# A change to a kernel

A Trainium2 kernel in Tile. Each change is traced through the code before it is run; then its result is given, and at the end why.

## The inputs

From the reference program:

~~~python
D_MODEL = 2048
BATCH = 1
SEQ = 256
DEPTH = 1
N_MEM = 256
HG_HEADS = 16
HG_KDIM = 128
HG_VDIM = 128
D_HG = HG_HEADS * HG_KDIM
D_HG_V = HG_HEADS * HG_VDIM
M2_HEADS = 32
M2_HEADDIM = 64
D_M2 = M2_HEADS * M2_HEADDIM
M2_GROUPS = 8
M2_DSTATE = 128
M2_CONV = 4
D_XBC = D_M2 + 2 * M2_GROUPS * M2_DSTATE
CHUNK = 64
XA_HEADS = 4
XA_HEADDIM = D_MODEL // XA_HEADS
D_FF = 5632
FFN_CONV = 3
NORM_EPS = 1e-6
M2_NORM_EPS = 1e-5
LB_FLOOR = 1e-30
IN_SPLITS = (D_HG, D_HG, D_HG_V, D_HG_V, D_M2, D_XBC, M2_HEADS, D_MODEL, D_MODEL)
N_IN = D_HG + D_HG + D_HG_V + D_HG_V + D_M2 + D_XBC + M2_HEADS + D_MODEL + D_MODEL
kernel_name = "hybrid_hgrn2_mamba2_gated_xattn_convglu"
_drawn_inputs = setup_inputs
def setup_inputs(seed: int = 0) -> dict:
    key = jax.random.key(seed)
    ks = jax.random.split(key, 32)
    L = DEPTH
    f32 = jnp.float32
    def nrm(k, shape, scale):
        return jax.random.normal(k, shape, f32) * scale
    dt0 = jnp.exp(jax.random.uniform(ks[8], (L, M2_HEADS), f32) * (math.log(0.1) - math.log(0.001))
                  + math.log(0.001))
    return {
        "x": nrm(ks[0], (BATCH, SEQ, D_MODEL), 1.0),
        "mem": nrm(ks[1], (BATCH, N_MEM, D_MODEL), 1.0),
        "mix_norm_g": 1.0 + nrm(ks[2], (L, D_MODEL), 0.02),
        "w_in": nrm(ks[3], (L, D_MODEL, N_IN), D_MODEL ** -0.5),
        "hg_lb_logits": 1.0 + nrm(ks[4], (L, D_HG), 0.3),
        "hg_norm_g": 1.0 + nrm(ks[5], (L, D_HG_V), 0.02),
        "m2_conv_w": nrm(ks[6], (L, M2_CONV, D_XBC), M2_CONV ** -0.5),
        "m2_conv_b": nrm(ks[7], (L, D_XBC), 0.02),
        "m2_dt_bias": dt0 + jnp.log(-jnp.expm1(-dt0)),
        "m2_A_log": jnp.log(jax.random.uniform(ks[9], (L, M2_HEADS), f32, 1.0, 16.0)),
        "m2_D": 1.0 + nrm(ks[10], (L, M2_HEADS), 0.1),
        "m2_norm_g": 1.0 + nrm(ks[11], (L, D_M2), 0.02),
        "w_branch_hg": nrm(ks[12], (L, D_HG_V, D_MODEL), D_HG_V ** -0.5),
        "w_branch_m2": nrm(ks[13], (L, D_M2, D_MODEL), D_M2 ** -0.5),
        "w_out": nrm(ks[14], (L, D_MODEL, D_MODEL), D_MODEL ** -0.5),
        "mem_norm_g": 1.0 + nrm(ks[15], (D_MODEL,), 0.02),
        "xa_norm_g": 1.0 + nrm(ks[16], (L, D_MODEL), 0.02),
        "xa_wq": nrm(ks[17], (L, D_MODEL, D_MODEL), D_MODEL ** -0.5),
        "xa_wkv": nrm(ks[18], (L, D_MODEL, 2 * D_MODEL), D_MODEL ** -0.5),
        "xa_wo": nrm(ks[19], (L, D_MODEL, D_MODEL), D_MODEL ** -0.5),
        "ffn_norm_g": 1.0 + nrm(ks[20], (L, D_MODEL), 0.02),
        "ffn_w_up": nrm(ks[21], (L, D_MODEL, 2 * D_FF), D_MODEL ** -0.5),
        "ffn_conv_w": nrm(ks[22], (L, FFN_CONV, D_FF), FFN_CONV ** -0.5),
        "ffn_conv_b": nrm(ks[23], (L, D_FF), 0.02),
        "ffn_w_down": nrm(ks[24], (L, D_FF, D_MODEL), D_FF ** -0.5),
        "final_norm_g": 1.0 + nrm(ks[25], (D_MODEL,), 0.02),
    }
def setup_inputs(seed=0):
    import zlib
    import numpy as np
    out = dict(_drawn_inputs(seed))
    spreads = {}
    factors = {'hg_norm_g': 5.746,
     'm2_conv_b': 4.096,
     'm2_norm_g': 6.069,
     'mem_norm_g': 8.0,
     'xa_norm_g': 8.0,
     'ffn_norm_g': 4.325,
     'ffn_conv_b': 6.233,
     'final_norm_g': 2.725}
    for name, (base, spread) in spreads.items():
        noise = np.random.default_rng([zlib.crc32(name.encode()), seed]).standard_normal(out[name].shape)
        drawn = base * np.exp(spread * noise) if base else spread * noise
        out[name] = __import__('jax').numpy.asarray(drawn.astype(out[name].dtype))
    for name, factor in factors.items():
        out[name] = (out[name] * factor).astype(out[name].dtype)
    return out
~~~

## The kernel

This version passes the check below. Parts that the changes do not touch are left out, as marked.

~~~python
from contextlib import ExitStack
import numpy as np
import concourse.bass as bass
import concourse.tile as tile
from concourse import mybir
from concourse._compat import with_exitstack
F32 = mybir.dt.float32
F32R = mybir.dt.float32r
I32 = mybir.dt.int32
U8 = mybir.dt.uint8
AF = mybir.ActivationFunctionType
ALU = mybir.AluOpType
AX = mybir.AxisListType
PSUM = bass.MemoryType.PSUM
DRAM = bass.MemoryType.DRAM
P = 128
T = 256
D = 2048
KD = D // P
FF = 5632
KF = FF // P
HEADS = 16
GROUPS = 8
EPS = 1e-6
M2_EPS = 1e-5
LN2 = 0.6931471805599453
LEVELS = (1, 2, 4, 8, 16, 32, 64)
PCOLS = {}
# ... lines 29 to 34 left out
NPAR = _off
SMALL = 5
B = 32
NS = 6
NST = 7
def down_steps(half):
    rest = list(range(NST, KF // 2))
    if half:
        rest = rest[-4:] + rest[:-4]
    steps = []
    for s, ordinary in enumerate((3, 2, 1, 2, 1, 1, 1) if half else (2, 2, 2, 2, 2, 2, 1)):
        steps += [(False, rest.pop(0)) for _ in range(ordinary)] + [(True, s)]
    return steps + [(False, k) for k in rest]
MASKW = SMALL * B
CONSTW = P + T + P + B
@with_exitstack
def hybrid_trunk(ctx, tc, xT, memT, par, cst, msk, w_k0, w_ka, w_va, w_hg, w_hv, w_ghg, w_bhg, w_dt,
                 w_m2, w_gm2, w_bm2, w_out, w_q, w_o, w_up, w_dn, fin_g, outT):
    nc = tc.nc
    V, S, G, PE = nc.vector, nc.scalar, nc.gpsimd, nc.tensor
    cp = ctx.enter_context(tc.tile_pool(name="cp", bufs=1))
    dp = ctx.enter_context(tc.tile_pool(name="dp", bufs=1, space=DRAM))
    big = ctx.enter_context(tc.tile_pool(name="big", bufs=1))
    wp = ctx.enter_context(tc.tile_pool(name="wp", bufs=3))
    pj = ctx.enter_context(tc.tile_pool(name="pj", bufs=4, space=PSUM))
    pl = ctx.enter_context(tc.tile_pool(name="pl", bufs=2, space=PSUM))
    pm_ = ctx.enter_context(tc.tile_pool(name="pmisc", bufs=2, space=PSUM))
    pin = []
    def mm(*args, **kwargs):
        ins = PE.matmul(*args, **kwargs)
        if pin:
            tc.keep_in_program_order(ins)
    order = [w_ka[n] for n in range(KD - NS)]
    for h in range(HEADS):
        if h % 4 == 0:
            order += [w_hv[h // 4, i] for i in range(4)]
        order += [w_hg[h, i] for i in range(3)]
    order += [w_dt[0]] + [w_m2[0, i] for i in range(6)]
    for c in range(4):
        order += [w_ghg[c, i] for i in range(4)] + [w_bhg[c, i] for i in range(4)]
    for g in range(1, GROUPS):
        order += [w_m2[g, i] for i in range(6)]
    NF = 2
    order += [w_gm2[c, i] for c in range(NF) for i in range(4)]
    for c in range(4):
        order += [w_bm2[c, i] for i in range(4)]
# ... lines 81 to 90 left out
    AHEAD = 2
    WB = 5
    ready = []
    state = {"issued": 0, "used": 0}
    def halves(w, c, d, table=None):
# ... lines 96 to 98 left out
        if c == a:
            hi = wp.tile([P, 1024], F32R, name="hi", bufs=WB)
            lo = wp.tile([P, 1024], F32R, name="lo", bufs=WB)
# ... lines 102 to 109 left out
        V.tensor_tensor(out=lo[:, c - a:d - a], in0=raw[:, c:d],
                        in1=hi[:, c - a:d - a].bitcast(F32), op=ALU.subtract)
    def fetch(pool=wp, name="raw", bufs=3):
        src = order[state["issued"]]
        state["issued"] += 1
        w = (pool.tile([P, 2048], F32, name=name, bufs=bufs), src.shape[1], [])
        return src, w
# ... lines 117 to 129 left out
    def seven_forms(raw):
        b11, b22, b12, b21 = [raw[:, 512 * i:512 * (i + 1)] for i in range(4)]
        forms = []
        def both(c, d):
            hi = wp.tile([P, 1024], F32R, name="hi", bufs=WB)
            lo = wp.tile([P, 1024], F32R, name="lo", bufs=WB)
            S.copy(out=hi[:, 0:d - c], in_=raw[:, c:d])
            V.tensor_tensor(out=lo[:, 0:d - c], in0=raw[:, c:d], in1=hi[:, 0:d - c].bitcast(F32),
                            op=ALU.subtract)
            forms.extend((hi[:, i:i + 512], lo[:, i:i + 512]) for i in range(0, d - c, 512))
        V.tensor_tensor(out=b12, in0=b12, in1=b22, op=ALU.add)
        both(0, 1024)
        both(1024, 2048)
        V.tensor_tensor(out=b11, in0=b11, in1=b12, op=ALU.add)
        V.tensor_tensor(out=b22, in0=b11, in1=b22, op=ALU.subtract)
        V.tensor_tensor(out=b21, in0=b11, in1=b21, op=ALU.add)
# ... lines 146 to 148 left out
    background = []
    def step():
        pin.append(True)
        for gen in list(background):
            if next(gen, False) is False:
                background.remove(gen)
        pin.pop()
    def drain():
        while background:
            step()
    def pause(n):
        for _ in range(n):
            yield True
    def prefetch(ahead):
        while state["issued"] < min(state["used"] + ahead, len(order)):
            issue()
    def weights():
        step()
        prefetch(1 + AHEAD)
        state["used"] += 1
        parts = ready.pop(0)
        return parts if state["used"] - 1 in sums else viewer(parts)
    def viewer(parts):
        def view(j, width):
            for a, b, hi, lo in parts:
                if a <= j * width < b:
                    o = j * width - a
                    return hi[:, o:o + width], lo[:, o:o + width]
        return view
    def hl_run(ps, parts, first, last, low_first=False):
        n = len(parts) - 1
        if low_first:
# ... lines 181 to 188 left out
        for i, (_, wl, hl) in enumerate(parts):
            mm(ps[:, 0:T], lhsT=wl, rhs=hl[:, 0:T], start=False, stop=last and i == n)
    def mm_run(ps, w, items, first, last, low_first=False):
        hl_run(ps, [(*w(j, P), hl) for j, hl in items], first, last, low_first)
    def project(hl):
        w = weights()
        ps = pj.tile([P, 512], F32, name="proj")
        mm_run(ps, w, [(k, hl[:, k, :]) for k in range(KD)], True, True, state["used"] % 2 == 0)
        return ps
    def project_tok(hl):
        ps = [pj.tile([P, 512], F32, name="proj") for _ in range(2)]
        for i in range(4):
            w = weights()
            for j in range(4):
                k = 4 * i + j
                wh, wl = w(j, 512)
                for g in range(2):
                    x1 = hl[:, k, g * P:(g + 1) * P]
                    x2 = hl[:, k, T + g * P:T + (g + 1) * P]
                    mm(ps[g], lhsT=x1, rhs=wh, start=(k == 0), stop=False)
                    mm(ps[g], lhsT=x1, rhs=wl, start=False, stop=False)
                    mm(ps[g], lhsT=x2, rhs=wh, start=False, stop=(k == KD - 1))
        return ps
    def join(pool, ps, out):
        tmp = pool.tile([P, T], F32, name="jt", bufs=2)
        S.copy(out=tmp, in_=ps[:, T:2 * T])
        V.tensor_tensor(out=out, in0=ps[:, 0:T], in1=tmp, op=ALU.add)
    def join_add(pool, ps, res, out):
        tmp = pool.tile([P, T], F32, name="jt", bufs=2)
        V.tensor_tensor(out=out, in0=ps[:, 0:T], in1=res, op=ALU.add)
        S.copy(out=tmp, in_=ps[:, T:2 * T])
        V.tensor_tensor(out=out, in0=out, in1=tmp, op=ALU.add)
    def split_scaled(dst, src, g):
        S.activation(out=dst[:, 0:T], in_=src, func=AF.Copy, scale=g)
        V.scalar_tensor_tensor(out=dst[:, T:2 * T], in0=src, scalar=g, in1=dst[:, 0:T].bitcast(F32),
                               op0=ALU.mult, op1=ALU.subtract)
    def split(dst, src):
        S.copy(out=dst[..., 0:T], in_=src)
        V.tensor_tensor(out=dst[..., T:2 * T], in0=src, in1=dst[..., 0:T].bitcast(F32), op=ALU.subtract)
    def rsqrt(out, ps, scale, eps_t):
        S.activation(out=out, in_=ps, func=AF.Ln, bias=eps_t, scale=scale)
        S.activation(out=out, in_=out, func=AF.Exp, scale=-0.5)
    def sumsq(pool, acc, src, first):
        if first:
            S.activation(out=acc, in_=src, func=AF.Square)
        else:
            sq = pool.tile([P, T], F32, name="sq", bufs=2)
            S.activation(out=sq, in_=src, func=AF.Square)
            V.tensor_tensor(out=acc, in0=acc, in1=sq, op=ALU.add)
    def row_rsqrt(pool, out, acc):
        ps = pm_.tile([P, 512], F32, name="misc")
        mm(ps[:, 0:T], lhsT=ones, rhs=acc, start=True, stop=True)
        rsqrt(out, ps[:, 0:T], 1.0 / D, eps_t)
    def col_rsqrt(out, acc):
        ps = pm_.tile([P, 512], F32, name="misc")
        for g in range(2):
            mm(ps[:, g:g + 1], lhsT=acc[:, g * P:(g + 1) * P], rhs=ones[:, 0:1],
                      start=True, stop=True)
        rsqrt(out, ps[:, 0:2], 1.0 / D, eps_t)
    s1 = big.tile([P, KD, 512], F32R, name="s1")
    s2 = big.tile([P, KD, 512], F32R, name="s2")
    par_t = cp.tile([P, NPAR], F32, name="par_t")
    cst_t = cp.tile([P, CONSTW], F32, name="cst_t")
    msk_t = cp.tile([P, MASKW], U8, name="msk_t")
    ones = cp.tile([P, P], F32, name="ones")
    eps_t = cp.tile([P, 1], F32, name="eps_t")
    eps2_t = cp.tile([P, 1], F32, name="eps2_t")
    G.memset(ones, 1.0)
    G.memset(eps_t, EPS)
    G.memset(eps2_t, M2_EPS)
    def pc(name, i=0, n=1):
        o, _ = PCOLS[name]
        return par_t[:, o + i:o + i + n]
# ... lines 262 to 265 left out
    kT_d = dp.tile([P, KD, T], F32, name="kT_d")
    h2_d = dp.tile([KD, P, T], F32, name="h2_d")
    rows_d = dp.tile([T, D], F32, name="rows_d")
    cum_d = dp.tile([32, T], F32, name="cum_d")
    r_mc = cp.tile([P, 2], F32, name="r_mc")
    with tc.tile_pool(name="st", bufs=1) as st:
        mraw = st.tile([P, KD, T], F32, name="mraw")
        xraw = big.tile([P, KD, T], F32, name="h")
        mski = st.tile([P, MASKW], I32, name="mski")
        macc = st.tile([P, T], F32, name="macc")
        xacc = st.tile([P, T], F32, name="xacc")
        r_mb = st.tile([P, T], F32, name="r_mb")
        r_xb = st.tile([P, T], F32, name="r_xb")
        nc.scalar.dma_start(out=par_t[:, 0:7 * KD], in_=par[:, 0:7 * KD])
        nc.scalar.preload_act_table_set("natural_log_exp_and_others")
        wps = pm_.tile([P, 512], F32, name="misc")
        for _ in range(8):
            mm(wps[:, 0:P], lhsT=ones, rhs=ones, start=True, stop=True)
        pss = [pj.tile([P, 512], F32, name="proj") for _ in range(4)] \
            + [pl.tile([P, 512], F32, name="lev") for _ in range(NS - 4)]
        W = NS * P
        def first_block(k, raw):
            split_scaled(s1[:, k, :], mraw[:, k, :], pc("mem_g", k))
            hi = wp.tile([P, 1024], F32R, name="hi", bufs=WB)
            lo = wp.tile([P, 1024], F32R, name="lo", bufs=WB)
            for c, d in ((0, W // 2), (W // 2, W)) if k < 2 else ((0, W),):
                S.copy(out=hi[:, c:d], in_=raw[:, c:d])
                V.tensor_tensor(out=lo[:, c:d], in0=raw[:, c:d], in1=hi[:, c:d].bitcast(F32),
                                op=ALU.subtract)
            sumsq(st, macc, mraw[:, k, :], k == 0)
            return hi, lo
        def column(n, k):
            c = slice(n * P, (n + 1) * P)
            return parts[k][0][:, c], parts[k][1][:, c], s1[:, k, :]
        parts = {}
        for kk in range(KD // 2):
            raw = st.tile([P, 2 * W], F32, name="raw0", bufs=4)
# ... lines 303 to 322 left out
        for n in range(KD):
# ... lines 324 to 339 left out
            if n >= 10:
                for k in range((n - 10) * KD // 6, (n - 9) * KD // 6):
                    u = st.tile([P, T], F32, name="u", bufs=2)
# ... lines 343 to 345 left out
            kt = st.tile([P, T], F32, name="kt", bufs=2)
# ... lines 347 to 349 left out
        V.tensor_copy(out=msk_t, in_=mski)
        lb = st.tile([P, 4, KD], F32, name="lb")
        V.tensor_tensor(out=lb[:, 0], in0=pc("lb", 0, KD), in1=pc("lb", 0, KD), op=ALU.subtract)
        S.activation(out=lb[:, 0], in_=lb[:, 0], func=AF.Exp)
        V.reciprocal(out=lb[:, 1], in_=lb[:, 0])
        V.tensor_tensor(out=lb[:, 0], in0=lb[:, 0], in1=lb[:, 1], op=ALU.mult)
        V.tensor_tensor(out=lb[:, 1], in0=lb[:, 0], in1=lb[:, 0], op=ALU.subtract)
        qsc = cp.tile([P, KD], F32, name="qsc")
        V.tensor_scalar(out=qsc, in0=lb[:, 1], scalar1=-(P ** -0.5), scalar2=P ** -0.5,
                        op0=ALU.mult, op1=ALU.add)
        V.tensor_scalar(out=lb[:, 2], in0=lb[:, 1], scalar1=1e-30, scalar2=2.0 ** 60,
                        op0=ALU.max, op1=ALU.mult)
        S.activation(out=lb[:, 3], in_=lb[:, 2], func=AF.Ln)
        lnl = cp.tile([P, KD], F32, name="lnl")
        nlnl = cp.tile([P, KD], F32, name="nlnl")
        V.tensor_scalar(out=lnl, in0=lb[:, 3], scalar1=-60.0 * LN2, scalar2=None, op0=ALU.add)
        V.tensor_scalar(out=nlnl, in0=lnl, scalar1=-1.0, scalar2=None, op0=ALU.mult)
    pm = big.tile([P, 2, D], F32, name="h")
    mx = ctx.enter_context(ExitStack())
    mp = mx.enter_context(tc.tile_pool(name="mp", bufs=1))
    ab = [mp.tile([P, 3 * P], F32, name=f"a{i}") for i in range(2)]
    for a in ab:
        G.memset(a, 0.0)
    ones_r = mp.tile([P, P], F32R, name="ones_r")
    V.tensor_copy(out=ones_r, in_=ones)
    def softplus_neg_abs(x, w, absolute=False):
        if not absolute:
            S.activation(out=w, in_=x, func=AF.Abs)
            x = w
        S.activation(out=w, in_=x, func=AF.Exp, scale=-1.0)
        S.activation(out=w, in_=w, func=AF.Ln, bias=1.0)
    def free(t, off, dims):
        return bass.AP(t.tensor, t.offset + off, [list(t.ap[0])] + [list(d) for d in dims])
    vtok = {}
    def hg_project(h):
        if h % 4 == 0:
            ps = project_tok(s2)
            v = mp.tile([P, 2, 512], F32, name="vc", bufs=2)
            for g in range(2):
                S.copy(out=v[:, g, :], in_=ps[g])
            vtok["v"] = v
        v = vtok["v"]
        kq = mp.tile([P, 2, T], F32, name="kq", bufs=2)
        zz = mp.tile([P, 2, T], F32, name="sz", bufs=2)
        ps = project(s2)
        tmp = mp.tile([P, T], F32, name="jt", bufs=2)
        S.activation(out=tmp, in_=ps[:, T:2 * T], func=AF.Copy, scale=qsc[:, h:h + 1])
        V.scalar_tensor_tensor(out=kq[:, 1, :], in0=ps[:, 0:T], scalar=qsc[:, h:h + 1], in1=tmp,
                               op0=ALU.mult, op1=ALU.add)
        ps = project(s2)
        join(mp, ps, zz[:, 0, :])
        ps = project(s2)
        join(mp, ps, zz[:, 1, :])
        return kq, zz, v
    def hg_scan(h, kq, zz, v):
        hv = (h % 4) * P
        w = mp.tile([P, 3, T], F32, name="w", bufs=1)
        S.activation(out=w[:, 0:2, :], in_=zz, func=AF.Abs)
        S.activation(out=w[:, 2, :], in_=zz[:, 0, :], func=AF.Abs, bias=nlnl[:, h:h + 1])
        softplus_neg_abs(w, w, absolute=True)
        lf = mp.tile([P, T], F32, name="lf", bufs=1)
        V.tensor_scalar(out=lf, in0=zz[:, 0, :], scalar1=lnl[:, h:h + 1], scalar2=0.0,
                        op0=ALU.max, op1=ALU.min)
        V.tensor_tensor(out=lf, in0=lf, in1=w[:, 0, :], op=ALU.subtract)
        V.tensor_tensor(out=lf, in0=lf, in1=w[:, 2, :], op=ALU.add)
        bb = mp.tile([P, 2, T], F32, name="bb", bufs=1)
        V.tensor_tensor_scan(out=bb[:, 1, :], data0=smask, data1=lf, initial=0.0,
                             op0=ALU.mult, op1=ALU.add)
        S.mul(out=bb[:, 0, :], in_=bb[:, 1, :], mul=-1.0)
        t = mp.tile([P, T], F32, name="t", bufs=1)
        V.scalar_tensor_tensor(out=t, in0=zz[:, 0, :], scalar=0.0, in1=w[:, 0, :],
                               op0=ALU.max, op1=ALU.add)
        S.activation(out=kq[:, 0, :], in_=t, func=AF.Exp, scale=-1.0)
        so = mp.tile([P, T], F32, name="ho", bufs=4)
        V.scalar_tensor_tensor(out=so, in0=zz[:, 1, :], scalar=0.0, in1=w[:, 1, :],
                               op0=ALU.min, op1=ALU.subtract)
        S.activation(out=so, in_=so, func=AF.Exp)
        ql = mp.tile([P, T // B, B + B // 2], F32, name="ql", bufs=1)
        q1 = ql[:, :, B:B + B // 2]
        S.copy(out=ql[:, :, 0:B], in_=kq[:, 1, :].rearrange("p (b t) -> p b t", t=B))
        S.activation(out=q1, in_=free(lf, 1, [(B, T // B), (2, B // 2)]), func=AF.Exp)
        e = [mp.tile([P, 3, T], F32, name=f"e{j}", bufs=1) for j in range(2)]
        lev = {hw: e[i // 3][:, i % 3, :] for i, hw in enumerate(LEVELS[1:])}
# ... lines 433 to 440 left out
        ec = mp.tile([P, T], F32, name="ec", bufs=1)
        S.activation(out=ec[:, 0:P], in_=bb[:, 0, 0:P], func=AF.Exp, bias=bb[:, 1, P - 1:P])
        S.activation(out=ec[:, P:T], in_=bb[:, 1, P:T], func=AF.Exp)
        yield True
        V.tensor_tensor(out=q1, in0=q1, in1=free(kq, T + 1, [(B, T // B), (2, B // 2)]), op=ALU.mult)
# ... lines 446 to 451 left out
        V.tensor_tensor(out=ecv, in0=ecv, in1=free(kq, 0, [(T + P, 2), (1, P)]), op=ALU.mult)
        yield from pause(2)
        a = ab[h % 2]
        lp = pl.tile([P, 512], F32, name="lev")
        ep = pl.tile([P, 512], F32, name="lev")
# ... lines 457 to 481 left out
        S.copy(out=a[:, P:2 * P], in_=ep[:, 0:P])
        sm = mp.tile([P, 2, B], F32, name="sm", bufs=1)
        l0 = lp[:, 0:2 * W1].rearrange("p (g t) -> p g t", g=2)
        V.tensor_tensor(out=sm, in0=l0[:, :, 0:B], in1=free(eyeb, 0, [(0, 2), (1, B)]), op=ALU.mult)
        V.copy_predicated(out=sm[:, :, 1:B:2], mask=free(msk_t, 1, [(0, 2), (2, B // 2)]),
                          data=l0[:, :, B:W1])
# ... lines 488 to 498 left out
        for blk in range(P // B):
            rows = slice(blk * B, (blk + 1) * B)
            V.tensor_copy(out=free(a[rows, :], blk * B, [(2 * P, 2), (1, B)]), in_=sm[rows])
        gap = 3 if h + 1 < HEADS else 2
        yield from pause(gap)
        ps = pm_.tile([P, 512], F32, name="misc")
        mm(ps[:, 0:T], lhsT=v[:, 0, hv:hv + P], rhs=a[:, 0:T], start=True, stop=False)
        mm(ps[:, P:T], lhsT=v[:, 1, hv:hv + P], rhs=a[:, T:3 * P], start=False, stop=True)
        V.tensor_tensor(out=so, in0=ps[:, 0:T], in1=so, op=ALU.mult)
        sq = mp.tile([P, T], F32, name="sq", bufs=1)
        S.activation(out=sq, in_=so, func=AF.Square)
        sqs = mp.tile([P, 2 * T], F32R, name="sqs", bufs=1)
        split(sqs, sq)
        yield from pause(gap)
        ps = pm_.tile([P, 512], F32, name="misc")
        for i in range(2):
            mm(ps[:, 0:T], lhsT=ones_r, rhs=sqs[:, i * T:(i + 1) * T], start=(i == 0),
                      stop=(i == 1))
        r = mp.tile([P, T], F32, name="r", bufs=1)
        rsqrt(r, ps[:, 0:T], 1.0 / P, eps_t)
        V.scalar_tensor_tensor(out=so, in0=so, scalar=pc("hg_g", h), in1=r,
                               op0=ALU.mult, op1=ALU.mult)
        split(yh[:, h, :], so)
    yh = big.tile([P, KD, 512], F32R, name="s1")
    for h in range(HEADS):
        background.append(hg_scan(h, *hg_project(h)))
    dt_tok = cp.tile([P, 2, 32], F32, name="dt_tok")
    cum_tok = cp.tile([P, 2, 32], F32, name="cum_tok")
    def m2_dt():
        ps = project(s2)
        raw = mp.tile([P, T], F32, name="t", bufs=1)
        join(mp, ps, raw)
        V.tensor_scalar(out=raw[0:32], in0=raw[0:32], scalar1=pc("dtb")[0:32], scalar2=None,
                        op0=ALU.add)
        w = mp.tile([P, T], F32, name="lf", bufs=1)
        softplus_neg_abs(raw[0:32], w[0:32])
        V.scalar_tensor_tensor(out=raw[0:32], in0=raw[0:32], scalar=0.0, in1=w[0:32],
                               op0=ALU.max, op1=ALU.add)
        an = mp.tile([P, 1], F32, name="sq", bufs=1)
        S.activation(out=an[0:32], in_=pc("alog")[0:32], func=AF.Exp)
        V.tensor_scalar(out=w[0:32], in0=raw[0:32], scalar1=an[0:32], scalar2=-1.0,
                        op0=ALU.mult, op1=ALU.mult)
        one = mp.tile([P, T], F32, name="ec", bufs=1)
        V.memset(one[0:32], 1.0)
        cum = mp.tile([P, T], F32, name="ho", bufs=4)
        V.tensor_tensor_scan(out=cum[0:32], data0=one[0:32], data1=w[0:32], initial=0.0,
                             op0=ALU.mult, op1=ALU.add)
        nc.sync.dma_start(out=cum_d, in_=cum[0:32])
        ps = pm_.tile([P, 512], F32, name="misc")
        for g in range(2):
            PE.transpose(ps[:, 32 * g:32 * g + 32], raw[0:32, g * P:(g + 1) * P], eye[0:32, 0:32])
            PE.transpose(ps[:, 64 + 32 * g:96 + 32 * g], cum[0:32, g * P:(g + 1) * P],
                         eye[0:32, 0:32])
        V.tensor_copy(out=dt_tok, in_=ps[:, 0:64].rearrange("p (g h) -> p g h", g=2))
        V.tensor_copy(out=cum_tok, in_=ps[:, 64:128].rearrange("p (g h) -> p g h", g=2))
    def m2_chunk(g, i):
        return 2 * g + i if i < 2 else (16 + g if i == 2 else 24 + g)
    def m2_project(g):
        sz = mp.tile([P, 6, T], F32, name="sz", bufs=2)
        cb = mp.tile([P, 4, T], F32, name="vc", bufs=2)
        nc.sync.dma_start(out=cb, in_=cum_d[4 * g:4 * g + 4, :].partition_broadcast(P))
        for i in range(4):
            c = m2_chunk(g, i)
            ps = project(s2)
            raw = mp.tile([P, T], F32, name="t", bufs=1)
            join(mp, ps, raw)
            o = sz[:, i, :]
            S.activation(out=o, in_=raw, func=AF.Identity, bias=pc("m2_cb", c),
                         scale=pc("m2_cw", 4 * c + 3))
            for s in range(1, 4):
                V.scalar_tensor_tensor(out=o[:, s:T], in0=raw[:, 0:T - s],
                                       scalar=pc("m2_cw", 4 * c + 3 - s), in1=o[:, s:T],
                                       op0=ALU.mult, op1=ALU.add)
        for i in range(4, 6):
            ps = project(s2)
            join(mp, ps, sz[:, i, :])
        return sz, cb
    def m2_scan(g, sz, cb):
        S.activation(out=sz, in_=sz, func=AF.Silu)
        lm = [mp.tile([P, 2, 3 * P], F32, name=f"e{j}", bufs=1) for j in range(2)]
# ... lines 579 to 590 left out
        ps = pm_.tile([P, 512], F32, name="misc")
# ... lines 592 to 595 left out
        V.tensor_tensor(out=free(cbm, 0, own), in0=free(ps, 0, own),
                        in1=free(tri, 0, [(0, 2), (1, P)]), op=ALU.mult)
        S.copy(out=cbm[:, P:T], in_=ps[:, P:T])
# ... lines 599 to 601 left out
        tp = pl.tile([P, 512], F32, name="lev")
# ... lines 603 to 606 left out
        xd = mp.tile([P, 2, T], F32, name="bb", bufs=1)
        V.tensor_tensor(out=xd.rearrange("p q (h c) -> p q h c", c=64),
                        in0=tp.rearrange("p (q h c) -> p q h c", q=2, c=64),
                        in1=free(dt_tok, 4 * g, [(32, 2), (1, 4), (0, 64)]), op=ALU.mult)
        yield True
        yp = pm_.tile([P, 512], F32, name="misc")
# ... lines 613 to 619 left out
        y = mp.tile([P, 2, T], F32, name="kq", bufs=2)
# ... lines 621 to 623 left out
        V.tensor_tensor(out=y, in0=y, in1=sz[:, 4:6, :], op=ALU.mult)
        sq = mp.tile([P, 2, T], F32, name="bb", bufs=1)
        S.activation(out=sq, in_=y, func=AF.Square)
        V.tensor_tensor(out=sq[:, 0, :], in0=sq[:, 0, :], in1=sq[:, 1, :], op=ALU.add)
# ... lines 628 to 630 left out
        ps = pm_.tile([P, 512], F32, name="misc")
        mm(ps[:, 0:T], lhsT=ones, rhs=sq[:, 0, :], start=True, stop=True)
        r = mp.tile([P, T], F32, name="r", bufs=1)
# ... lines 634 to 638 left out
    def gate():
        ps = project_tok(s2)
        sg = mp.tile([P, 2, 512], F32, name="sz", bufs=2)
        for g in range(2):
            S.activation(out=sg[:, g, :], in_=ps[g], func=AF.Sigmoid)
        return sg
    m2_dt()
    scan = m2_scan(0, *m2_project(0))
    for c in range(4):
        sg = gate()
        if c == 3:
            background.append(scan)
        ps = project_tok(yh)
        for g in range(2):
            V.tensor_tensor(out=pm[:, g, c * 512:(c + 1) * 512], in0=ps[g], in1=sg[:, g, :], op=ALU.mult)
    ym = big.tile([P, KD, 512], F32R, name="s1")
    for g in range(1, GROUPS):
        background.append(m2_scan(g, *m2_project(g)))
    def turn(c):
        for j in range(2):
            tp = pl.tile([P, 512], F32, name="lev")
            for i in range(2):
                for g in range(2):
                    n = 4 * c + 2 * j + i
                    ins = PE.transpose(tp[:, i * T + g * P:i * T + (g + 1) * P],
                                       pm[:, g, n * P:(n + 1) * P], eye)
                    tc.keep_in_program_order(ins)
            split(mg[:, 4 * c + 2 * j:4 * c + 2 * j + 2, :], tp.rearrange("p (n t) -> p n t", n=2))
    def turn_later(c, steps):
        yield from pause(steps)
        turn(c)
    sgs = [gate() for c in range(NF)]
    for c in range(4):
        if c == 2:
            mg = big.tile([P, KD, 512], F32R, name="s2")
# ... lines 674 to 676 left out
        ps = project_tok(ym)
        sg = sgs[c]
# ... lines 679 to 688 left out
    ap = xp.enter_context(tc.tile_pool(name="ap", bufs=1))
    h1 = big.tile([P, KD, T], F32, name="h")
    u2 = big.tile([P, KD, 512], F32R, name="s1")
    acc = ap.tile([P, T], F32, name="acc", bufs=1)
    pss = [pj.tile([P, 512], F32, name="proj") for _ in range(4)]
# ... lines 694 to 699 left out
    for n in range(KD):
        if n % 2 == 0:
            xr = ap.tile([P, 2, T], F32, name="xr", bufs=2)
            nc.sync.dma_start(out=xr, in_=xT[:, n:n + 2, :])
        ps = pss[n] if n < 4 else project(mg)
# ... lines 705 to 707 left out
    r_qc = ap.tile([P, 2], F32, name="r_qc")
    col_rsqrt(r_qc, acc)
    qs_c = ap.tile([P, 2], F32, name="qs_c")
    V.tensor_scalar(out=qs_c, in0=r_qc, scalar1=512.0 ** -0.5, scalar2=None, op0=ALU.mult)
    m2s = big.tile([P, KD, 512], F32R, name="s2")
    pTs = []
    def attend(h, qT, kT):
        yield True
        prs = []
        for g in range(2):
            ps = pm_.tile([P, 512], F32, name="misc")
            hl_run(ps, [(qT[:, c, g * P:(g + 1) * P], qT[:, c, T + g * P:T + (g + 1) * P],
                         kT[:, c, :]) for c in range(4)], True, True)
            pr = ap.tile([P, T], F32, name="pr", bufs=2)
            join(ap, ps, pr)
            mxv = ap.tile([P, 4], F32, name="mxv", bufs=2)
# ... lines 724 to 732 left out
        pT = ap.tile([P, 2, 512], F32R, name="pT", bufs=4)
        for g in range(2):
            tp = pl.tile([P, 512], F32, name="lev")
# ... lines 736 to 743 left out
    def weigh(h, v):
        for c in range(4):
            cs = slice(c * P, (c + 1) * P)
            ps = pm_.tile([P, 512], F32, name="misc")
            hl_run(ps, [(v[:, 2 * m, cs], v[:, 2 * m + 1, cs], pTs[h][:, m, :]) for m in range(2)],
                   True, True)
            o = ap.tile([P, T], F32, name="o", bufs=2)
            join(ap, ps, o)
            split(oh[:, 4 * h + c, :], o)
            if c == 1:
                yield True
    for h in range(4):
        kr = ap.tile([P, 4, T], F32, name="kr", bufs=1)
        nc.sync.dma_start(out=kr, in_=kT_d[:, 4 * h:4 * h + 4, :])
        kT = ap.tile([P, 4, 512], F32R, name="kH", bufs=2)
        S.copy(out=kT[:, :, 0:T], in_=kr)
        V.tensor_tensor(out=kT[:, :, T:2 * T], in0=kr, in1=kT[:, :, 0:T].bitcast(F32),
                        op=ALU.subtract)
        qT = ap.tile([P, 4, 512], F32R, name="qT", bufs=1)
        for c in range(4):
            k = 4 * h + c
            if c % 2 == 0:
                mr = ap.tile([P, 2, T], F32, name="xr", bufs=2)
                nc.sync.dma_start(out=mr, in_=memT[:, k:k + 2, :])
            ps = project(u2)
            q = ap.tile([P, T], F32, name="o", bufs=2)
# ... lines 770 to 773 left out
    oh = big.tile([P, KD, 512], F32R, name="s1")
    for h in range(4):
        ps = project_tok(m2s)
        v = ap.tile([P, 4, 512], F32R, name="kH", bufs=2)
# ... lines 778 to 784 left out
    u3 = big.tile([P, KD, 512], F32R, name="s2")
    acc = ap.tile([P, T], F32, name="acc", bufs=1)
    for n in range(KD):
        ps = project(oh)
        join_add(ap, ps, h1[:, n, :], h1[:, n, :])
        ht = ap.tile([P, T], F32, name="o", bufs=2)
        V.transpose(out=ht, in_=h1[:, n, :])
# ... lines 792 to 794 left out
    r_f = cp.tile([P, T], F32, name="r_f")
    row_rsqrt(ap, r_f, acc)
    xp.close()
    fp = ctx.enter_context(tc.tile_pool(name="fp", bufs=1))
    ha = fp.tile([P, KF - 24, 512], F32R, name="ha")
    hb = big.tile([P, 8, 512], F32R, name="h")
    hc = big.tile([P, KD, 512], F32R, name="s1")
# ... lines 802 to 804 left out
    fu = fx.enter_context(tc.tile_pool(name="fu", bufs=1))
    h2_sq = h2_d.rearrange("n (b i) t -> i (n b) t", i=B)
    for c in range(KF):
# ... lines 808 to 812 left out
        ps = project(u3)
        g = fu.tile([P, T], F32, name="g", bufs=1)
        join(fu, ps, g)
        V.tensor_tensor(out=g, in0=g, in1=r_f, op=ALU.mult)
        gc = fu.tile([P, T], F32, name="gc", bufs=2)
        S.activation(out=gc, in_=g, func=AF.Identity, bias=pc("f_cb", c), scale=pc("f_cw", 3 * c + 2))
# ... lines 819 to 822 left out
        S.activation(out=gc, in_=gc, func=AF.Gelu)
        V.tensor_tensor(out=gc, in0=gc, in1=r_f, op=ALU.mult)
        ps = project(u3)
        up = fu.tile([P, T], F32, name="up", bufs=1)
        join(fu, ps, up)
        V.tensor_tensor(out=gc, in0=gc, in1=up, op=ALU.mult)
        split(hid[c], gc)
    fx.close()
    fd = ctx.enter_context(tc.tile_pool(name="fd", bufs=1))
    xs = big.tile([P, NST, 3, 256], F32R, name="s2")
    def inputs(k, g):
        return hid[k][:, g * P:(g + 1) * P], hid[k][:, T + g * P:T + (g + 1) * P]
    def input_forms(s):
        k = 2 * s
        tmp = fd.tile([P, 4, 512], F32, name="c")
        a, d = ha[:, k:k + 2, 0:T], ha[:, k:k + 2, T:2 * T]
        V.tensor_tensor(out=tmp[:, 0:2, 0:T], in0=a.bitcast(F32), in1=d.bitcast(F32), op=ALU.add)
# ... lines 840 to 844 left out
        S.copy(out=xs[:, s, :, 0:P], in_=three)
        V.tensor_tensor(out=xs[:, s, :, P:2 * P], in0=three, in1=xs[:, s, :, 0:P].bitcast(F32),
                        op=ALU.subtract)
        S.copy(out=ha[:, k, P:T], in_=y3)
        V.tensor_tensor(out=ha[:, k, T + P:2 * T], in0=y3, in1=ha[:, k, P:T].bitcast(F32),
                        op=ALU.subtract)
    def mm_tok(ps, x, w, start=False, stop=False):
        mm(ps, lhsT=x[0], rhs=w[0], start=start, stop=False)
        mm(ps, lhsT=x[0], rhs=w[1], start=False, stop=False)
        mm(ps, lhsT=x[1], rhs=w[0], start=False, stop=stop)
    rows = outT.rearrange("(g p) c -> p g c", p=P)
    ss = fd.tile([P, 2, 5], F32, name="ss")
    for i in range(2):
        steps = down_steps(i)
        acc = [pj.tile([P, 512], F32, name="proj") for _ in range(4)]
        own = [pl.tile([P, 512], F32, name="lev") for _ in range(2)] \
            + [pm_.tile([P, 512], F32, name="misc") for _ in range(2)]
        if i:
            acc, own = own, acc
        for j, (seven, q) in enumerate(steps):
# ... lines 865 to 867 left out
            if j == 10 * i:
                gr = fd.tile([P, 1024], F32, name="gr")
# ... lines 870 to 902 left out
            if seven and q == NST - 1:
                c = fd.tile([P, 4, 512], F32, name="c") if i == 0 else \
                    big.tile([P, 4, 512], F32, name="h")
# ... lines 906 to 910 left out
                for b in range(4):
                    hr = fd.tile([P, 512], F32, name="hr", bufs=2)
# ... lines 913 to 924 left out
    def then(ins):
        tc.keep_in_program_order(ins)
    two = wp.tile([P, 4, 512], F32, name="raw", bufs=3)
    for b, c0, c1, slot in ((0, 0, 512, 2), (1, 0, 512, 3), (2, 0, 512, 2), (3, 0, 256, 3),
# ... lines 929 to 931 left out
        then(V.tensor_tensor(out=o, in0=acc[b][:, c0:c1], in1=o,
                             op=ALU.subtract if b == 2 else ALU.add))
        then(S.activation(out=acc[b][:, c0:c1], in_=o, func=AF.Square,
                          accum_out=ss[:, g, slot:slot + 1]))
        then(V.tensor_tensor(out=two[:, b, c0:c1], in0=o, in1=gr[:, n * 512 + c0:n * 512 + c1],
                             op=ALU.mult))
        if n == 1 and (g == 0 or slot == 4):
            r = fd.tile([P, 2], F32, name="r", bufs=2)
# ... lines 940 to 955 left out
            nc.sync.dma_start(out=rows[:, g, 1536:2048], in_=y)
def _cols(w):
    k, n = w.shape
    return np.ascontiguousarray(
        w.reshape(k // P, P, n // P, P).transpose(2, 1, 0, 3)).reshape(n // P, P, k)
def _toks(w):
    k, n = w.shape
    return np.ascontiguousarray(
        w.reshape(4, k // (4 * P), P, n // 512, 512).transpose(3, 0, 2, 1, 4)
    ).reshape(n // 512, 4, P, 2048)
def _vec(v):
    return np.asarray(v).reshape(-1, P).T
def _tokens(x):
    return np.ascontiguousarray(np.asarray(x).reshape(T, KD, P).transpose(2, 1, 0))
def _layout(inp):
    f = np.float32
    w_in = inp["w_in"][0]
    cut = lambda a, n: w_in[:, a:a + n]
    hg = np.stack([_cols(cut(0, 2048)), _cols(cut(2048, 2048)), _cols(cut(6144, 2048))], 1)
    z = _cols(cut(8192, 2048)).reshape(GROUPS, 2, P, 2048)
    xs = _cols(cut(10240, 2048)).reshape(GROUPS, 2, P, 2048)
    b = _cols(cut(12288, 1024))[:, None]
    c = _cols(cut(13312, 1024))[:, None]
    dt = np.zeros((D, P), f)
    dt[:, :32] = cut(14336, 32)
# ... lines 981 to 990 left out
    par = np.zeros((P, NPAR), f)
    def put(name, a):
        o, w = PCOLS[name]
        par[:a.shape[0], o:o + w] = a
# ... lines 995 to 1009 left out
    cst = np.zeros((P, CONSTW), f)
# ... lines 1011 to 1015 left out
    cst[:, P + T + P:] = np.tile(np.eye(B, dtype=f), (P // B, 1))
    s, t = (i % B)[:, None], np.arange(B)[None, :]
    msk = np.concatenate([(s // (2 * w) == t // (2 * w)) & (s % (2 * w) < w) & (t % (2 * w) >= w)
                          for w in LEVELS[:SMALL]], 1).astype(np.int32)
    return {
        "xT": _tokens(inp["x"]), "memT": _tokens(inp["mem"]), "par": par, "cst": cst, "msk": msk,
        "w_k0": np.ascontiguousarray(k0).reshape(KD // 2, P, 2 * NS * P), "w_ka": ka[NS:], "w_va": _toks(wkv[:, D:]),
        "w_hg": hg, "w_hv": _toks(cut(4096, 2048)), "w_ghg": _toks(cut(14368, 2048)),
        "w_bhg": _toks(inp["w_branch_hg"][0]), "w_dt": _cols(dt),
        "w_m2": np.concatenate([xs, b, c, z], 1), "w_gm2": _toks(cut(16416, 2048)),
        "w_bm2": _toks(inp["w_branch_m2"][0]), "w_out": out,
        "w_q": _cols(inp["xa_wq"][0]), "w_o": _cols(inp["xa_wo"][0]),
        "w_up": np.stack([up[:KF], up[KF:]], 1),
# ... lines 1029 to 1031 left out
def kernel(**inputs):
# ... lines 1033 to 1037 left out
    for name, a in arrays.items():
        feed[f"in_{name}"] = np.ascontiguousarray(a)
        args.append(nc.dram_tensor(f"in_{name}", a.shape, mybir.dt.from_np(a.dtype),
                                   kind="ExternalInput").ap())
    out = nc.dram_tensor("out", (T, D), F32, kind="ExternalOutput").ap()
# ... lines 1043 to 1047 left out
~~~

## The check

Each version is built for the chip and then run in the instruction-level simulator with its race detector on. The run must end, and the outputs must be finite and agree with the reference within bounds. A version can fail by a data race, a semaphore race, a deadlock, NaN or inf, wrong values, a read of memory that it has not written, or a refusal by the build. The simulator fills memory that was never written with NaN and refuses most reads of bytes that still belong to an earlier tile. Tile gives a tile its slot at its first write; tiles of one tag take their slots in the order in which the code first writes them, while other ready work may be reordered; a deadlock over slots is found when the kernel is built.

## Change 1, to the kernel above

~~~diff
--- before.py
+++ after.py
@@ -48,7 +48,7 @@
 MASKW = SMALL * B
 CONSTW = P + T + P + B
 @with_exitstack
-def hybrid_trunk(ctx, tc, xT, memT, par, cst, msk, w_k0, w_ka, w_va, w_hg, w_hv, w_ghg, w_bhg, w_dt,
+def hybrid_trunk(ctx, tc, xT, memT, par, cst, msk, w_k0, w_ka, w_va, w_hg, w_hv, w_hog, w_ghg, w_bhg, w_dt,
                  w_m2, w_gm2, w_bm2, w_out, w_q, w_o, w_up, w_dn, fin_g, outT):
     nc = tc.nc
     V, S, G, PE = nc.vector, nc.scalar, nc.gpsimd, nc.tensor
@@ -65,13 +65,15 @@
         if pin:
             tc.keep_in_program_order(ins)
     order = [w_ka[n] for n in range(KD - NS)]
-    for h in range(HEADS):
-        if h % 4 == 0:
-            order += [w_hv[h // 4, i] for i in range(4)]
-        order += [w_hg[h, i] for i in range(3)]
+    order += [w_hv[0, i] for i in range(4)] + [w_hog[0, i] for i in range(4)]
+    for h in range(1, HEADS, 2):
+        order += [w_hg[h - 1 + i // 2, i % 2] for i in range(4)]
+        q = h // 4 + 1
+        tok = w_ghg[h % 4 // 2] if q == HEADS // 4 else w_hog[q] if h % 4 == 1 else w_hv[q]
+        order += [tok[i] for i in range(4)]
     order += [w_dt[0]] + [w_m2[0, i] for i in range(6)]
     for c in range(4):
-        order += [w_ghg[c, i] for i in range(4)] + [w_bhg[c, i] for i in range(4)]
+        order += [w_ghg[c, i] for i in range(4) if c >= 2] + [w_bhg[c, i] for i in range(4)]
     for g in range(1, GROUPS):
         order += [w_m2[g, i] for i in range(6)]
     NF = 2
@@ -370,8 +372,6 @@
     ab = [mp.tile([P, 3 * P], F32, name=f"a{i}") for i in range(2)]
     for a in ab:
         G.memset(a, 0.0)
-    ones_r = mp.tile([P, P], F32R, name="ones_r")
-    V.tensor_copy(out=ones_r, in_=ones)
     def softplus_neg_abs(x, w, absolute=False):
         if not absolute:
             S.activation(out=w, in_=x, func=AF.Abs)
@@ -380,38 +380,61 @@
         S.activation(out=w, in_=w, func=AF.Ln, bias=1.0)
     def free(t, off, dims):
         return bass.AP(t.tensor, t.offset + off, [list(t.ap[0])] + [list(d) for d in dims])
-    vtok = {}
+    def hg_values():
+        ps = project_tok(s2)
+        v = mp.tile([P, 2, 512], F32, name="vc", bufs=2)
+        for g in range(2):
+            S.copy(out=v[:, g, :], in_=ps[g])
+        return v
+    def hg_gates():
+        ps = project_tok(s2)
+        w = mp.tile([P, 2, 512], F32, name="sz", bufs=2)
+        sg = mp.tile([P, 2, 512], F32, name="sg", bufs=2)
+        for g in range(2):
+            S.activation(out=w[:, g, :], in_=ps[g], func=AF.Abs)
+            S.activation(out=sg[:, g, :], in_=ps[g], func=AF.Relu, scale=-1.0)
+        softplus_neg_abs(w, w, absolute=True)
+        V.tensor_tensor(out=sg, in0=sg, in1=w, op=ALU.add)
+        S.activation(out=sg, in_=sg, func=AF.Exp, scale=-1.0)
+        return sg
     def hg_project(h):
-        if h % 4 == 0:
-            ps = project_tok(s2)
-            v = mp.tile([P, 2, 512], F32, name="vc", bufs=2)
-            for g in range(2):
-                S.copy(out=v[:, g, :], in_=ps[g])
-            vtok["v"] = v
-        v = vtok["v"]
+        ps = project(s2)
         kq = mp.tile([P, 2, T], F32, name="kq", bufs=2)
-        zz = mp.tile([P, 2, T], F32, name="sz", bufs=2)
-        ps = project(s2)
         tmp = mp.tile([P, T], F32, name="jt", bufs=2)
         S.activation(out=tmp, in_=ps[:, T:2 * T], func=AF.Copy, scale=qsc[:, h:h + 1])
         V.scalar_tensor_tensor(out=kq[:, 1, :], in0=ps[:, 0:T], scalar=qsc[:, h:h + 1], in1=tmp,
                                op0=ALU.mult, op1=ALU.add)
         ps = project(s2)
+        zz = mp.tile([P, 1, T], F32, name="sz", bufs=2)
         join(mp, ps, zz[:, 0, :])
-        ps = project(s2)
-        join(mp, ps, zz[:, 1, :])
-        return kq, zz, v
-    def hg_scan(h, kq, zz, v):
-        hv = (h % 4) * P
-        w = mp.tile([P, 3, T], F32, name="w", bufs=1)
-        S.activation(out=w[:, 0:2, :], in_=zz, func=AF.Abs)
-        S.activation(out=w[:, 2, :], in_=zz[:, 0, :], func=AF.Abs, bias=nlnl[:, h:h + 1])
+        return kq, zz
+    def turned(y):
+        yq = mp.tile([P, T], F32, name="yq", bufs=1)
+        V.transpose(out=yq, in_=y)
+        yd = dp.tile([P, T], F32, name="y_d", bufs=4)
+        for b in range(P // B):
+            G.dma_start(out=yd.rearrange("(n i) (b f) -> b i n f", i=B, b=P // B)[b],
+                        in_=yq[b * B:(b + 1) * B, :].rearrange("i (n f) -> i n f", n=P // B))
+        yc = mp.tile([P, T], F32, name="yc", bufs=2)
+        G.dma_start(out=yc, in_=yd)
+        return yc
+    def split_turned(dst, yc, g):
+        y = mp.tile([P, T], F32, name="jt", bufs=2)
+        S.activation(out=y.rearrange("p (g b t) -> p g b t", b=P // B, g=2),
+                     in_=yc.rearrange("p (b g t) -> p g b t", b=P // B, g=2), func=AF.Copy, scale=g)
+        split(dst, y)
+    def hg_scan(h, kq, zz, v, sg):
+        hv = slice((h % 4) * P, (h % 4 + 1) * P)
+        yield from pause(2 * (h % 2))
+        w = mp.tile([P, 2, T], F32, name="w", bufs=1)
+        S.activation(out=w[:, 0, :], in_=zz[:, 0, :], func=AF.Abs)
+        S.activation(out=w[:, 1, :], in_=zz[:, 0, :], func=AF.Abs, bias=nlnl[:, h:h + 1])
         softplus_neg_abs(w, w, absolute=True)
         lf = mp.tile([P, T], F32, name="lf", bufs=1)
         V.tensor_scalar(out=lf, in0=zz[:, 0, :], scalar1=lnl[:, h:h + 1], scalar2=0.0,
                         op0=ALU.max, op1=ALU.min)
         V.tensor_tensor(out=lf, in0=lf, in1=w[:, 0, :], op=ALU.subtract)
-        V.tensor_tensor(out=lf, in0=lf, in1=w[:, 2, :], op=ALU.add)
+        V.tensor_tensor(out=lf, in0=lf, in1=w[:, 1, :], op=ALU.add)
         bb = mp.tile([P, 2, T], F32, name="bb", bufs=1)
         V.tensor_tensor_scan(out=bb[:, 1, :], data0=smask, data1=lf, initial=0.0,
                              op0=ALU.mult, op1=ALU.add)
@@ -420,10 +443,6 @@
         V.scalar_tensor_tensor(out=t, in0=zz[:, 0, :], scalar=0.0, in1=w[:, 0, :],
                                op0=ALU.max, op1=ALU.add)
         S.activation(out=kq[:, 0, :], in_=t, func=AF.Exp, scale=-1.0)
-        so = mp.tile([P, T], F32, name="ho", bufs=4)
-        V.scalar_tensor_tensor(out=so, in0=zz[:, 1, :], scalar=0.0, in1=w[:, 1, :],
-                               op0=ALU.min, op1=ALU.subtract)
-        S.activation(out=so, in_=so, func=AF.Exp)
         ql = mp.tile([P, T // B, B + B // 2], F32, name="ql", bufs=1)
         q1 = ql[:, :, B:B + B // 2]
         S.copy(out=ql[:, :, 0:B], in_=kq[:, 1, :].rearrange("p (b t) -> p b t", t=B))
@@ -499,29 +518,38 @@
         for blk in range(P // B):
             rows = slice(blk * B, (blk + 1) * B)
             V.tensor_copy(out=free(a[rows, :], blk * B, [(2 * P, 2), (1, B)]), in_=sm[rows])
-        gap = 3 if h + 1 < HEADS else 2
+        gap = 4 if h + 1 < HEADS else 2
         yield from pause(gap)
         ps = pm_.tile([P, 512], F32, name="misc")
-        mm(ps[:, 0:T], lhsT=v[:, 0, hv:hv + P], rhs=a[:, 0:T], start=True, stop=False)
-        mm(ps[:, P:T], lhsT=v[:, 1, hv:hv + P], rhs=a[:, T:3 * P], start=False, stop=True)
-        V.tensor_tensor(out=so, in0=ps[:, 0:T], in1=so, op=ALU.mult)
-        sq = mp.tile([P, T], F32, name="sq", bufs=1)
-        S.activation(out=sq, in_=so, func=AF.Square)
-        sqs = mp.tile([P, 2 * T], F32R, name="sqs", bufs=1)
-        split(sqs, sq)
+        mm(ps[:, 0:P], lhsT=a[:, 0:P], rhs=v[:, 0, hv], start=True, stop=True)
+        mm(ps[:, P:T], lhsT=a[:, P:T], rhs=v[:, 0, hv], start=True, stop=False)
+        mm(ps[:, P:T], lhsT=a[:, T:3 * P], rhs=v[:, 1, hv], start=False, stop=True)
+        y = mp.tile([P, T], F32, name="y", bufs=1)
+        yv = y.rearrange("p (b g c) -> p g b c", g=2, c=B)
+        pv = ps[:, 0:T].rearrange("p (g b c) -> p g b c", g=2, c=B)
+        V.tensor_tensor(out=yv, in0=pv, in1=sg[:, :, hv].rearrange("p g (b c) -> p g b c", c=B),
+                        op=ALU.mult)
+        r = mp.tile([P, 4], F32, name="rt", bufs=2)
+        for g in range(2):
+            S.activation(out=pv[:, g], in_=yv[:, g], func=AF.Square, accum_out=r[:, g:g + 1])
+        rsqrt(r[:, 2:4], r[:, 0:2], 1.0 / P, eps_t)
+        for g in range(2):
+            S.activation(out=yv[:, g], in_=yv[:, g], func=AF.Copy, scale=r[:, 2 + g:3 + g])
+        yc = turned(y)
         yield from pause(gap)
-        ps = pm_.tile([P, 512], F32, name="misc")
-        for i in range(2):
-            mm(ps[:, 0:T], lhsT=ones_r, rhs=sqs[:, i * T:(i + 1) * T], start=(i == 0),
-                      stop=(i == 1))
-        r = mp.tile([P, T], F32, name="r", bufs=1)
-        rsqrt(r, ps[:, 0:T], 1.0 / P, eps_t)
-        V.scalar_tensor_tensor(out=so, in0=so, scalar=pc("hg_g", h), in1=r,
-                               op0=ALU.mult, op1=ALU.mult)
-        split(yh[:, h, :], so)
+        split_turned(yh[:, h, :], yc, pc("hg_g", h))
     yh = big.tile([P, KD, 512], F32R, name="s1")
+    vs, sgs = [hg_values()], [hg_gates()]
     for h in range(HEADS):
-        background.append(hg_scan(h, *hg_project(h)))
+        background.append(hg_scan(h, *hg_project(h), vs[h // 4], sgs[h // 4]))
+        if h % 2 and h // 4 + 1 == HEADS // 4:
+            c = h % 4 // 2
+            for g, ps in enumerate(project_tok(s2)):
+                S.copy(out=pm[:, g, c * 512:(c + 1) * 512], in_=ps)
+        elif h % 4 == 1:
+            sgs.append(hg_gates())
+        elif h % 4 == 3:
+            vs.append(hg_values())
     dt_tok = cp.tile([P, 2, 32], F32, name="dt_tok")
     cum_tok = cp.tile([P, 2, 32], F32, name="cum_tok")
     def m2_dt():
@@ -534,13 +562,13 @@
         softplus_neg_abs(raw[0:32], w[0:32])
         V.scalar_tensor_tensor(out=raw[0:32], in0=raw[0:32], scalar=0.0, in1=w[0:32],
                                op0=ALU.max, op1=ALU.add)
-        an = mp.tile([P, 1], F32, name="sq", bufs=1)
+        an = mp.tile([P, 1], F32, name="an", bufs=1)
         S.activation(out=an[0:32], in_=pc("alog")[0:32], func=AF.Exp)
         V.tensor_scalar(out=w[0:32], in0=raw[0:32], scalar1=an[0:32], scalar2=-1.0,
                         op0=ALU.mult, op1=ALU.mult)
-        one = mp.tile([P, T], F32, name="ec", bufs=1)
+        one = mp.tile([P, T], F32, name="r", bufs=1)
         V.memset(one[0:32], 1.0)
-        cum = mp.tile([P, T], F32, name="ho", bufs=4)
+        cum = mp.tile([P, T], F32, name="y", bufs=1)
         V.tensor_tensor_scan(out=cum[0:32], data0=one[0:32], data1=w[0:32], initial=0.0,
                              op0=ALU.mult, op1=ALU.add)
         nc.sync.dma_start(out=cum_d, in_=cum[0:32])
@@ -645,12 +673,17 @@
     m2_dt()
     scan = m2_scan(0, *m2_project(0))
     for c in range(4):
-        sg = gate()
+        o = pm[:, :, c * 512:(c + 1) * 512]
+        if c < 2:
+            sg = o
+            S.activation(out=o, in_=o, func=AF.Sigmoid)
+        else:
+            sg = gate()
         if c == 3:
             background.append(scan)
         ps = project_tok(yh)
         for g in range(2):
-            V.tensor_tensor(out=pm[:, g, c * 512:(c + 1) * 512], in0=ps[g], in1=sg[:, g, :], op=ALU.mult)
+            V.tensor_tensor(out=o[:, g, :], in0=ps[g], in1=sg[:, g, :], op=ALU.mult)
     ym = big.tile([P, KD, 512], F32R, name="s1")
     for g in range(1, GROUPS):
         background.append(m2_scan(g, *m2_project(g)))
@@ -971,7 +1004,7 @@
     f = np.float32
     w_in = inp["w_in"][0]
     cut = lambda a, n: w_in[:, a:a + n]
-    hg = np.stack([_cols(cut(0, 2048)), _cols(cut(2048, 2048)), _cols(cut(6144, 2048))], 1)
+    hg = np.stack([_cols(cut(0, 2048)), _cols(cut(2048, 2048))], 1)
     z = _cols(cut(8192, 2048)).reshape(GROUPS, 2, P, 2048)
     xs = _cols(cut(10240, 2048)).reshape(GROUPS, 2, P, 2048)
     b = _cols(cut(12288, 1024))[:, None]
@@ -1020,7 +1053,7 @@
     return {
         "xT": _tokens(inp["x"]), "memT": _tokens(inp["mem"]), "par": par, "cst": cst, "msk": msk,
         "w_k0": np.ascontiguousarray(k0).reshape(KD // 2, P, 2 * NS * P), "w_ka": ka[NS:], "w_va": _toks(wkv[:, D:]),
-        "w_hg": hg, "w_hv": _toks(cut(4096, 2048)), "w_ghg": _toks(cut(14368, 2048)),
+        "w_hg": hg, "w_hv": _toks(cut(4096, 2048)), "w_hog": _toks(cut(6144, 2048)), "w_ghg": _toks(cut(14368, 2048)),
         "w_bhg": _toks(inp["w_branch_hg"][0]), "w_dt": _cols(dt),
         "w_m2": np.concatenate([xs, b, c, z], 1), "w_gm2": _toks(cut(16416, 2048)),
         "w_bm2": _toks(inp["w_branch_m2"][0]), "w_out": out,
~~~

### Trace

1. Diff in order.
 - Signature and `order`: adds `w_hog`, regroups the stream, moves `w_ghg[0..1]` ahead of `w_dt`.
 - `ones_r` is removed.
 - `hg_values`, `hg_gates` (tags `vc`, `sz`, new `sg`); `hg_project` makes two projections, `zz` has one row.
 - `turned`, `split_turned`: tags `yq`, `yc`, `jt`, DRAM tag `y_d`.
 - `hg_scan`: `w` has two rows, `so` is gone, the value matmul is turned round, tags `y`, `rt`, gap is 4.
 - Driver loop fills `vs`, `sgs` and raw gates in `pm`.
 - `m2_dt`: tags `an`, `r`, `y`.
 - Gate loop uses `pm` in place for c<2.
 - `_layout`: `w_hg` of two, new `w_hog`.

2. Does each `weights()` get its block? The order starts hv[0], hog[0], and the code runs `hg_values()` then `hg_gates()`. For h=1 the order adds hg[0,0], hg[0,1], hg[1,0], hg[1,1], then hog[1]; the code does two projections for heads 0 and 1, then `h % 4 == 1` calls gates. h=3 adds hv[1] and calls values. h=7: q=2, hv[2]. h=11: hv[3]. h=13: q=4, w_ghg[0], and the code takes `c = h % 4 // 2` = 0; h=15 gives w_ghg[1], c=1. Afterwards c<2 consumes only `w_bhg`, as `if c >= 2` orders it. Length: the old 64+32 equals the new 8+64+24, so later positions, including those behind `sums`, do not move. Within a head, block 0 feeds `kq` and block 1 `zz`, matching the stacked `cut(0)`, `cut(2048)`. The dict puts `w_hog` between `w_hv` and `w_ghg`, as the signature does; the argument passing is partly left out.

3. When do background segments run? Number steps with h=1's first projection as 0. Pair k: even head at 8k-2, 8k-1; odd head at 8k, 8k+1; token blocks at 8k+2 to 8k+5. Scan 0 starts at 0. Scan 1 is appended after step 1, and `pause(2 * (h % 2))` takes steps 2 and 3, so it starts at 4. Scan 2 starts at 8. The spacing is four, so scan h starts at 4h; on the printed yields its level segment is at 4h+3, the value segment at 4h+7 and the final split at 4h+11. The left-out parts of `hg_scan` could hold further yields; that cannot be settled here.

4. Do the slots of `sg` and `vc` free in time? `sgs[2]` is first written after step 21 and needs `sgs[0]`, last read by scan 3 at 19. `sgs[3]` comes after 37; scan 7 reads `sgs[1]` at 35. `vs[2]` comes after 29, scan 3 at 19; `vs[3]` after 45, scan 7 at 35. `cb` of group 0 comes after step 62, and `vs[2]` ended at 51. So the release precedes each new write in program order, by two steps at the tightest.

5. Smaller tags. `kq` of head 2 is written after step 6, and scan 0 has reached its level segment at 3. `kq` of head 3 comes after 8; scan 1's level segment is at 7. `zz1` is read at 4 and the next `sz` tile is written after 5. `ab[0]`: scan 0 reads at 7, scan 2 writes at 11. `yc` has two buffers: scan 0 reads at 11, scan 2 writes at 15. `cum` in `y` is written after step 62; scan 13 used `y` at 59, scan 14 writes it at 63, after the DMA and transposes of `cum` in program order. `one` in `r` has no live user then. No cycle appears.

6. Is `yh` whole before its read? Scan 14 splits at 56+11=67. Scan 15 has gap 2: level segment 63, value 65, split 67. `m2_dt` takes step 62 and `m2_project(0)` 63 to 68; `project_tok(yh)` starts at 69 and touches k=14 and 15 only after its fourth step, 72. Each write is emitted ahead of the matmul reading it.

7. Matmul orientation. `lhsT=a[:, 0:P]`, `rhs=v[:, 0, hv]` give tokens 0..127 by 128 value columns. The second group's `start` clears `has_written` in that bank; the Trainium skill's PSUM page says it clears bits, not data, and group one is finished, so its sums stay. Group two adds `a[:, T:3P]` with `v[:, 1]`, matching the old products. All operands are F32 SBUF, the output one bank.

8. Elementwise work. `V.tensor_tensor` has one PSUM input, `pv`, and SBUF `sg`. The Square writes fp32 into `pv`, legal for ScalarE, and after the product has read it. `accum_out` sums 128 columns per token, scaled by 1/P, as before. `hg_gates`: relu(-x)+ln(1+exp(-|x|)) is softplus(-x), and exp of its negative is sigmoid(x); it is finite everywhere.

9. The turn. `y` column is b*64+g*32+c. The 32-block transpose gives `yq[pb*32+c, b*64+g*32+t]`. The DMA for block pb writes `yd[n*32+i, pb*64+f]` from `yq[pb*32+i, n*64+f]`: row n*32+i is the value column, f = g*32+t. Four parts cover all 256 columns, both sides shaped [32,4,64], with partition in dim 0 on the SBUF side. `split_turned` reads (b g t) and writes (g b t), giving token g*128+pb*32+t. `hg_g` per partition is then the value column. Does the reload race with the stores? The DMA page says DMAs are unordered without the completion semaphore; `yd` is a pool tile, so its write-then-read dependency is tracked and waited on.

10. `pm` early: its slot belonged to `xraw`, inside the closed `st` block. At h=13 and 15 both g halves are copied, so `o` for c=0,1 is fully written before Sigmoid reads it. The product reads and writes `o` elementwise at the same addresses.

11. Removed names: printed reads of `ones_r`, `so`, `ho`, `sqs` are all gone. Left-out lines of `m2_scan` could name these tags; not settled here.

12. Space. Per partition: `big` 32768+32768+16384=81920; `wp` 24576+20480+20480=65536; printed `cp` tiles other than `par_t` about 4672. `mp`: ab 3072, vc 8192, kq 4096, sz 12288, jt 2048, w 2048, lf 1024, bb 2048, t 1024, ql 1536, e 6144, ec 1024, sm 256, r 1024, sg 8192, yq 1024, yc 2048, y 1024, rt and an about 96: 58208. Together 210336 plus `par_t`, against about 208 KiB by the SBUF page. That leaves about 2,500 for `par_t`, whose width NPAR is left out; visible uses suggest about 450 to 500 columns, near 2000 bytes. Growth is 12384 less 8704, or 3680. It appears to fit narrowly, provided hidden `m2_scan` tiles add no new tag.

13. Weighing: order, slots, layout and values all close. The riskiest new access is `yc`'s load of `y_d`, closed by the tracked tile between the `G.dma_start` stores and the load. The remaining risk is the narrow space total, with a refusal by the build as the failure it would bring. A pass is forecast.

Verdict before the run: it passes the check (chance of passing: 71 in 100).

### Result

The version passed the check. It also gave the right result on a Trainium2 chip.

## Why change 1 passed

A near version deadlocked:

~~~text
DeadlockException: Deadlock detected!
Tile ql_5455 (needed by I-5456, InstTensorCopy from kernel.py::447) is waiting for a slot of tag 'ql' (without tag= or offset=, a tile's tag is its name) of pool 'mp' (bufs=1); all of that tag's slots are held by ql_5424.
Tile kq_5514 (needed by I-5517, InstTensorScalarPtr from kernel.py::404) is waiting for a slot of tag 'kq' (without tag= or offset=, a tile's tag is its name) of pool 'mp' (bufs=2); all of that tag's slots are held by kq_5165, kq_5267.
[cut]
~~~

From that version to this one (the hunks that bear on the fault; 2 others are left out):

~~~diff
--- before.py
+++ after.py
@@ -69,9 +69,10 @@
     for h in range(1, HEADS, 2):
         order += [w_hg[h - 1 + i // 2, i % 2] for i in range(4)]
-        if h // 4 + 1 < HEADS // 4:
-            order += [(w_hog if h % 4 == 1 else w_hv)[h // 4 + 1, i] for i in range(4)]
+        q = h // 4 + 1
+        tok = w_ghg[h % 4 // 2] if q == HEADS // 4 else w_hog[q] if h % 4 == 1 else w_hv[q]
+        order += [tok[i] for i in range(4)]
     order += [w_dt[0]] + [w_m2[0, i] for i in range(6)]
     for c in range(4):
-        order += [w_ghg[c, i] for i in range(4)] + [w_bhg[c, i] for i in range(4)]
+        order += [w_ghg[c, i] for i in range(4) if c >= 2] + [w_bhg[c, i] for i in range(4)]
     for g in range(1, GROUPS):
         order += [w_m2[g, i] for i in range(6)]
@@ -542,9 +543,12 @@
     for h in range(HEADS):
         background.append(hg_scan(h, *hg_project(h), vs[h // 4], sgs[h // 4]))
-        if h % 2 and h // 4 + 1 < HEADS // 4:
-            if h % 4 == 1:
-                sgs.append(hg_gates())
-            else:
-                vs.append(hg_values())
+        if h % 2 and h // 4 + 1 == HEADS // 4:
+            c = h % 4 // 2
+            for g, ps in enumerate(project_tok(s2)):
+                S.copy(out=pm[:, g, c * 512:(c + 1) * 512], in_=ps)
+        elif h % 4 == 1:
+            sgs.append(hg_gates())
+        elif h % 4 == 3:
+            vs.append(hg_values())
     dt_tok = cp.tile([P, 2, 32], F32, name="dt_tok")
     cum_tok = cp.tile([P, 2, 32], F32, name="cum_tok")
~~~

The tag that the message names is the single-buffered `ql`: each scan fills it in its first segment, and at least the segment after the first yield still uses it. On the printed yields the level segment runs three steps after the start. It is enough that the next scan does not start before those users are emitted. Three steps later is enough, since within a step the older scan runs first, and the version before the change also starts scans three steps apart.

With `yield from pause(2 * (h % 2))` and four token blocks after every odd head, scan h starts at step 4h, so the old `ql` user is emitted first. For h=13 and h=15 the blocks come from `tok = w_ghg[h % 4 // 2] if q == HEADS // 4 ...` and the `project_tok(s2)` branch that copies into `pm`.

The near version gave heads 12 to 15 no blocks. Head 13 then projects at steps 48 and 49, head 14 at 50 and 51. Scan 13 pauses at 50 and 51 and starts at 52; scan 14 also starts at 52. Two `ql` tiles are opened in one step, with the first one's later users emitted behind the second's copy. That fits `ql_5455` waiting for `ql_5424`; likely these are heads 14 and 13. `kq_5514` is likely head 15, written after step 52 while heads 13 and 14 hold both slots.

The rule, from the message and the code: a slot is safe if it is released by instructions that precede the next tile's first write; if later ones release it, the build deadlocks when these depend on that write or on work that waits behind it. A build deadlock leaves no program, so the near version never reached a chip.

The trace in hindsight. The forecast was right. Step 3 decided it: its spacing of four steps is what the near version lost for the last heads. 

Step 5 tested `kq`, `ab[0]`, `yc`, `cum` and `one`, but never `ql`, the tag that failed nearby. It also did not ask why `one` moved from `ec` to `r`: scan 15 fills `ec` at step 60 and uses it from 61, around `m2_dt` at 62. Steps 3, 11 and 12 rested on left-out lines, and step 12 guessed the width of `par_t`. The pass settles that the space fits, that hidden lines name no missing tile, and that hidden yields do not break the spacing. The chip result supports the `y_d` ordering.

To carry over. When blocks are moved in or out between generator-driven scans, recount each scan's start step through the last heads, and check every single-buffered tag kept across a yield against the next scan's first write.
